# A change to a kernel

A Trainium2 kernel in raw Bass. Each change is traced through the code before it is run; then its result is given, and at the end why.

## The inputs

From the reference program:

~~~python
D_MODEL = 1024
BATCH = 1
SEQ = 256
DEPTH = 2
PLE_DIM = 256
MLA_HEADS = 8
MLA_NOPE = 64
MLA_ROPE = 32
MLA_V = 64
MLA_QK = MLA_NOPE + MLA_ROPE
MLA_Q_LORA = 384
MLA_KV_LORA = 128
ROPE_THETA = 10000.0
Q_BLOCK = 128
FNET_GROUPS = 4
GQA_Q_HEADS = 8
GQA_KV_HEADS = 2
GQA_GROUP = GQA_Q_HEADS // GQA_KV_HEADS
GQA_HEAD_DIM = 64
WINDOW = 128
WIN_BLOCK = 128
FFN_DIM = -(-8 * D_MODEL // (3 * 256)) * 256
RMS_EPS = 1e-6
IN_SPLITS = (MLA_Q_LORA, MLA_KV_LORA, MLA_ROPE,
             GQA_Q_HEADS * GQA_HEAD_DIM, GQA_KV_HEADS * GQA_HEAD_DIM, GQA_KV_HEADS * GQA_HEAD_DIM,
             D_MODEL, D_MODEL, D_MODEL)
IN_COLS = sum(IN_SPLITS)
N_HEADS = 16
HEAD_DIM = 64
ATTN_DIM = N_HEADS * HEAD_DIM
ROT_DIM = HEAD_DIM // 4
ROPE_THETA_2 = 500000.0
D_FF = 2816
FFN_RESIDUAL_WEIGHT = 0.5
N_A_LAYERS = DEPTH // 2
N_B_LAYERS = DEPTH - N_A_LAYERS
DILATION_PAIRS = ((128, 1), (512, 4), (2048, 16))
MOBA_BLOCK = 256
MOBA_TOPK = 3
MOBA_Q_CHUNK = 32
def setup_inputs(seed=0):
    out = dict(first_inputs(seed))
    for name, value in second_inputs(seed + 1).items():
        if name != "x":
            out[name + "_2"] = value
    return out
def setup_inputs(seed=0):
    import zlib
    import numpy as np
    out = dict(_drawn_inputs(seed))
    spreads = {}
    factors = {'mla_q_norm': 3.635,
     'gqa_sink': 5.743,
     'ffn1_norm_2': 8.0,
     'mix_norm_2': 8.0,
     'ffn2_norm_2': 8.0,
     'kv_norm_2': 8.0,
     'final_norm_2': 2.727}
    for name, (base, spread) in spreads.items():
        noise = np.random.default_rng([zlib.crc32(name.encode()), seed]).standard_normal(out[name].shape)
        drawn = base * np.exp(spread * noise) if base else spread * noise
        out[name] = __import__('jax').numpy.asarray(drawn.astype(out[name].dtype))
    for name, factor in factors.items():
        out[name] = (out[name] * factor).astype(out[name].dtype)
    return out
~~~

## The kernel

This version passes the check below. Parts that the changes do not touch are left out, as marked.

~~~python
import math
from collections import namedtuple
from contextlib import ExitStack
import numpy as np
import concourse.bass as bass
from concourse import mybir
P = 128
S = 256
T = S // P
D = 1024
DT = D // P
DEPTH = 2
PLE = 256
EPS = 1e-6
H1 = 8
NOPE, ROPE, VD = 64, 32, 64
QK = NOPE + ROPE
Q_LORA, KV_LORA = 384, 128
LORA = Q_LORA + KV_LORA
G_HD, G_KV = 64, 2
THETA1 = 10000.0
FGROUPS = 4
FW = D // FGROUPS
Z_SMALL = LORA + ROPE + H1 * G_HD + 2 * G_KV * G_HD
Z_QC = LORA + ROPE
Z_KC = Z_QC + H1 * G_HD
Z_VC = Z_KC + G_KV * G_HD
Z_CUTS = (0, 512, 1024, Z_SMALL)
FFN = 2816
CH = 256
NCH = FFN // CH
H2, HD2, ROT = 16, 64, 16
THETA2 = 500000.0
WINDOWS = ((128, 1), (512, 4), (2048, 16))
SLOTS = 3
UW = 2048
NYQ = FW // 2
FCOLS = FW + 2
BIG = 1e30
ANGLE_STEPS = 25
PART_STEPS = 6
F32 = mybir.dt.float32
F32R = mybir.dt.float32r
I32 = mybir.dt.int32
ALU = mybir.AluOpType
ACT = mybir.ActivationFunctionType
AX = mybir.AxisListType
U_Z, U_UQ, U_UKV, U_DFT = 0, 6, 8, 9
U_GATE_B, U_BR_B, U_GATE_A, U_BR_A, U_GATE_C, U_BR_C = 10, 14, 18, 22, 24, 28
U_OUT, U_PROJ, U_FFN, U_PGATE, UNITS1 = 30, 34, 35, 68, 72
UNITS_FFN = 3 * NCH
SPIN = "va"
def runs(*parts):
    return "".join(k * n for k, n in parts)
HALF1 = runs(("v", 6), ("a", 4), ("a", 2), ("v", 12), ("a", 4), ("v", 4), ("a", 2), ("v", 2),
             ("a", 2), ("v", 2), ("v", 2), ("a", 2), ("v", 2), ("a", 2))
HF_Z, HF_UQ, HF_UKV, HF_F, HF_GB, HF_BB, HF_GA, HF_BA, HF_GC, HF_BC, HF_OUT, HF_PROJ, HF_DOWN, HF_PG = (
    0, 6, 10, 12, 24, 28, 32, 34, 36, 38, 40, 42, 44, 46)
HALF2 = runs(("v", 2), ("a", 8), ("v", 2), ("v", 2), ("a", 2), ("v", 2), ("a", 6), ("v", 2), ("v", 2))
TURN1 = runs(("v", 4), ("v", 2), ("a", 2), ("v", 2), ("av", 4), ("a", 16), ("v", 2),
             ("v", 4), ("v", 4), ("v", 2), ("a", 2), ("v", 2), ("v", 4))
TN_MIX, TN_C, TN_QC, TN_KC, TN_Q, TN_K, TN_HEAD, TN_P, TN_MERGE, TN_FFN, TN_HID, TN_PLE = (
    0, 4, 6, 8, 10, 14, 18, 34, 36, 40, 44, 50)
TURNS_FFN = 3 * T
TURN_FFN2 = (("v", 4 + T), ("a", T), ("v", T))
TURN2 = runs(*TURN_FFN2, ("v", 4), ("a", 4), ("v", 4), ("a", 16), *TURN_FFN2, ("v", 4),
             *TURN_FFN2, ("v", 4), ("v", 4), ("a", 4), ("a", 16), *TURN_FFN2)
TURN_HI1 = runs(("1", 6), ("0", 28), ("1", 12), ("0", T), ("1", T), ("1", 4))
HI_FFN2 = (("1", 4 + T), ("0", T), ("1", T))
TURN_HI2 = runs(*HI_FFN2, ("1", 4), ("0", 24), *HI_FFN2, ("1", 4), *HI_FFN2, ("1", 4), ("0", 24), *HI_FFN2)
COLUMNS = NCH - 2
assert len(TURN_HI1) == len(TURN1) and len(TURN_HI2) == len(TURN2)
SCORE1 = runs(("a", H1), ("v", H1))
SCORE2 = runs(("v", 2 * H2))
CLASSES = {
    "half": (HALF1, HALF2),
    "turn": (TURN1, TURN2),
    "score": (SCORE1, SCORE2),
    "gu": ("v" * (2 * NCH), "v" * (2 * NCH * 4)),
    "pair": ("v" * H1, "v" * H2),
}
PROBS = 3
WARM_SHORT, WARM_LONG, WARM_START = 6, 3, 0
AHEAD_ONE, AHEAD_TWO = 6, 3
BASE = 1
BY_DMA = ("landed", "gain_in", "aux_in")
PER_LAYER = dict(
    landed=32 * UNITS1 // SLOTS, hi=UNITS1, lo=UNITS1,
    half_done=len(HALF1), turn_done=len(TURN1), score_done=2 * H1, gu_done=2 * NCH, pair_done=H1,
    half_hi=3 * FGROUPS, mirror_hi=FGROUPS, mirror_lo=FGROUPS, turn_hi=TURN_HI1.count("1"), pair_hi=H1,
    first_hi=2, squared=14, inverse=14, gain_in=48, aux_in=32, silu=2 * T + COLUMNS,
    inner_hi=COLUMNS, inner_lo=COLUMNS, times=2 * COLUMNS, low_half=2 * COLUMNS, spread=T,
    h_ready=6, c_ready=2, x_ready=6, e_ready=2, merged=2,
    q_ready=1, k_ready=1, kc_ready=1, shift=2 * H1, expd=H1, probs=2 * H1, alibi=H1,
    v_link=40, g_link=15, trig=1,
)
for _c, (_one, _) in CLASSES.items():
    for _e in SPIN:
        PER_LAYER[f"{_c}_read_{_e}"] = _one.count(_e)
PER_CHUNK = dict(landed=32, hi=3, lo=3, used=2, gu_done=2, gu_read_v=2, silu=1, inner_hi=1, inner_lo=1,
                 times=2, low_half=2)
def unit_ends():
    used = 0
    def plain(n):
        nonlocal used
        out = [("used", used + i + 1) for i in range(n)]
        used += n
        return out
    def wide(units, hf):
        return [*plain(units - 1), ("half_done", hf + 2)]
    def ffn(gu, hf):
        out = [*plain(1), ("gu_done", gu + 2)]
        for c in range(1, NCH):
            out += [*plain(1), ("gu_done", gu + 2 * c + 2), *plain(1)]
        return [*out, ("half_done", hf + 2)]
    one = []
    for c in range(3):
        one += [*plain(1), ("half_done", HF_Z + 2 * c + 2)]
    one += [("half_done", HF_UQ + 2), ("half_done", HF_UQ + 4), ("half_done", HF_UKV + 2)]
    one += [("half_done", HF_F + 3 * FGROUPS)]
    for c in range(4):
        one += [*plain(1), ("half_done", HF_GB + 2 * c + 2)]
    for units, hf in ((4, HF_GA), (2, HF_BA), (4, HF_GC), (2, HF_BC),
                      (4, HF_OUT), (1, HF_PROJ)):
        one += wide(units, hf)
    one += ffn(0, HF_DOWN) + wide(4, HF_PG)
    assert len(one) == UNITS1
    per_layer, used = used, 0
    def values(hf):
        return [*wide(2, hf), *wide(2, hf + 2)]
    two = ffn(0, 0) + wide(4, 2) + wide(4, 4) + values(6) + wide(4, 10)
    two += ffn(2 * NCH, 12) + wide(4, 14) + ffn(4 * NCH, 16)
    two += wide(4, 18) + values(20) + wide(4, 24) + ffn(6 * NCH, 26)
    return one, two, per_layer
ENDS1, ENDS2, PER_LAYER["used"] = unit_ends()
class Ready:
    def __init__(self, before=None, amid=None, rest=None, seam=False, rows_first=False):
        self.before = before or (lambda t, kt: None)
        self.amid = amid or (lambda t, kt: None)
# ... lines 140 to 144 left out
class Place:
# ... lines 146 to 148 left out
    def at(self, name, n):
        key = {"landed": "landed", "gain_in": "gain_in"}.get(name.rstrip("0123456789"), name)
        per = PER_LAYER[key]
        if self.layer is None:
            v = DEPTH * per + n
        elif n >= 0:
            v = self.layer * per + n
        else:
            assert DEPTH == 2
            v = self.layer * (per + n)
        if self.chunk is not None:
            v = v + self.chunk * PER_CHUNK[key]
        return v if key in BY_DMA else v + BASE
    def read(self, cls, k):
        one, two = CLASSES[cls]
# ... lines 164 to 169 left out
    def end_of(self, u):
        if self.layer is None and u >= 0:
            return ENDS2[u]
        if u >= UNITS1:
            name, n = ENDS1[u - UNITS1]
            assert ENDS1[u - UNITS1] == ENDS2[u - UNITS1]
# ... lines 176 to 180 left out
def two_blocks(nc, A, out):
    ctx = ExitStack()
    with ctx:
# ... lines 184 to 205 left out
        mask = sb("mask", [P, T, S])
# ... lines 207 to 267 left out
        df = dist_at[:, 2 * S:4 * S].rearrange("p (t n) -> p t n", t=T)
# ... lines 269 to 273 left out
        def sem(name):
            if name not in sems:
                sems[name] = ctx.enter_context(nc.semaphore(name))
            return sems[name]
        counted = [sem(name) for name in PER_LAYER if name not in BY_DMA]
        landed = [sem(f"landed{s}") for s in range(SLOTS)]
        s_in = {n: sem(f"in_{n}") for n in ("x0", "x1", "gain", "pos", "const", "mask", "out", "out_r")}
        s_setup = sem("setup")
        s_setup_g = sem("setup_g")
        s_parts = sem("parts")
# ... lines 284 to 306 left out
        def _(sp):
            w = Place()
            def load(u, parts):
                sp.wait_ge(sem("lo"), w.at("lo", u - SLOTS + 1))
                assert len(parts) == 2
                for dst, src in parts:
                    sp.dma_start(dst, src).then_inc(landed[u % SLOTS], 16)
            def block(name, li, k0, kts, n0, cols):
                src = A[name][bass.ds(li, 1), k0 * P:(k0 + kts) * P, n0:n0 + cols]
                return src.rearrange("a (k p) n -> p (a k) n", p=P)
            def wide(u, name, li, k0, n0=0):
                v = u_view(raw, u, 2, D)
                load(u, [(v[:, k:k + 1, :], block(name, li, k0 + k, 1, n0, D)) for k in range(2)])
            def ffn_units(u, names, li):
                wg, wu, wd = names
                def gu(u, k0, n0):
                    v = raw[:, u % SLOTS, :].rearrange("p (k g n) -> p k g n", k=4, g=2)
                    parts = []
                    for g, name in enumerate((wg, wu)):
                        src = A[name][bass.ds(li, 1), k0 * P:(k0 + 4) * P, bass.ds(n0, CH)]
                        parts.append((v[:, :, g, :], src.rearrange("a (k p) n -> p (a k) n", p=P)))
                    load(u, parts)
                def down(u, row0):
                    v = u_view(raw, u, 2, D)
                    parts = []
                    for k in range(2):
                        src = A[wd][bass.ds(li, 1), bass.ds(row0 + k * P, P), :]
                        parts.append((v[:, k, :], src.rearrange("a p n -> p (a n)")))
                    load(u, parts)
# ... lines 336 to 352 left out
            with sp.Fori(0, DEPTH) as li:
                w.layer = li
                for c in range(3):
                    n0, cols = Z_CUTS[c], Z_CUTS[c + 1] - Z_CUTS[c]
                    for j in range(2):
                        v = u_view(raw, 2 * c + j, 4, cols)
                        load(2 * c + j, [(v[:, k:k + 2, :], block("w_in", li, 4 * j + k, 2, n0, cols)) for k in (0, 2)])
                for j in range(2):
                    cols = H1 * QK // 2
                    v = u_view(raw, U_UQ + j, 3, cols)
                    load(U_UQ + j, [(v[:, 0:2, :], block("w_uq", li, 0, 2, j * cols, cols)),
                                    (v[:, 2:3, :], block("w_uq", li, 2, 1, j * cols, cols))])
                v = u_view(raw, U_UKV, 1, D)
                load(U_UKV, [(v[:, :, n:n + 512], block("w_ukv", li, 0, 1, n, 512)) for n in (0, 512)])
                v = u_view(raw, U_DFT, 2, 3 * FCOLS)
                load(U_DFT, [(v[:, k, :], A["dft"][k * P:(k + 1) * P, :]) for k in range(2)])
                for u0, name, first in ((U_GATE_B, "w_in", Z_SMALL + D), (U_BR_B, "w_branch_b", 0)):
                    for u in range(4):
                        v = u_view(raw, u0 + u, 4, D // 2)
                        load(u0 + u, [(v[:, k:k + 2, :], block(name, li, 4 * (u % 2) + k, 2,
                                                              first + u // 2 * (D // 2), D // 2))
                                      for k in (0, 2)])
                for u0, g0, br, name, tiles in ((U_GATE_A, 0, U_BR_A, "w_branch_a", 4),
                                                (U_GATE_C, 2, U_BR_C, "w_branch_c", 4)):
                    for j in range(4):
                        wide(u0 + j, "w_in", li, 2 * j, Z_SMALL + g0 * D)
                    for j in range(tiles // 2):
                        wide(br + j, name, li, 2 * j)
                for j in range(4):
                    wide(U_OUT + j, "w_out", li, 2 * j)
                wide(U_PROJ, "w_ple_proj", li, 0)
                ffn_units(U_FFN, ("w_ffn_gate", "w_ffn_up", "w_ffn_down"), li)
                for j in range(4):
                    wide(U_PGATE + j, "w_ple_gate", li, 2 * j)
# ... lines 387 to 431 left out
        def _(pe):
# ... lines 433 to 446 left out
            def product(parts, start, stop, weights_lo=None, amid=None, rows_lo=None, rows_first=False, half=None):
                def by_lo_weights(last_pass):
                    if weights_lo is not None:
                        weights_lo()
                    for i, (outs, hi, lo, whs, wls) in enumerate(parts):
                        if amid is not None:
                            amid(i)
                        for o, a in zip(outs, wls):
                            last = nc.tensor.matmul(o, hi, a, start=False,
                                                    stop=last_pass and stop and i == len(parts) - 1)
                    return last
                def by_lo_rows(last_pass):
                    if rows_lo is not None:
                        rows_lo()
                    for i, (outs, hi, lo, whs, wls) in enumerate(parts):
                        for o, a in zip(outs, whs):
                            last = nc.tensor.matmul(o, lo, a, start=False,
                                                    stop=last_pass and stop and i == len(parts) - 1)
                    return last
                for i, (outs, hi, lo, whs, wls) in enumerate(parts):
                    if half is not None and 2 * i == len(parts):
# ... lines 468 to 475 left out
            def unit_product(u, t, kt, parts, start, stop, ready=None, by_halves=False):
                ready = ready or AT_ONCE
                if t == 0:
                    if by_halves:
                        pe.wait_ge(sem("first_hi"), w.at("first_hi", u + 1))
# ... lines 481 to 485 left out
                return product(parts, start, stop,
# ... lines 487 to 539 left out
            def ffn(u, gu, tn, hf, ready, between=None, by_columns=False):
# ... lines 541 to 604 left out
                def inner_there(c):
                    pe.wait_ge(sem("inner_lo"), w.at("inner_lo", nth * COLUMNS + c))
# ... lines 607 to 649 left out
                with pe.Fori(0, COLUMNS - 1) as i:
# ... lines 651 to 733 left out
            def attend_beside(heads, others, singles):
                n = len(heads)
                assert len(others) == n
# ... lines 737 to 750 left out
            def layer1():
# ... lines 752 to 811 left out
                def over_tokens(g):
# ... lines 813 to 819 left out
                    parts = []
                    for t in range(T):
                        for part, c0 in ((0, FCOLS), (1, 2 * FCOLS)):
                            a = part * P
                            parts.append(([bank[:, 0:FCOLS]], fa_hi[:, t, a:a + P], fa_lo[:, t, a:a + P],
                                          [dh[:, t, c0:c0 + FCOLS]], [dl[:, t, c0:c0 + FCOLS]]))
                    product(parts, True, True, rows_lo=width_lo_there)
# ... lines 827 to 891 left out
                pe.wait_ge(sem("aux_in"), w.at("aux_in", 32))
# ... lines 893 to 931 left out
            for li in range(DEPTH):
                w.layer = li
# ... lines 934 to 1070 left out
        def stat_of(w, n):
            return n % PER_LAYER["squared"] if w.layer is not None else n
# ... lines 1073 to 1078 left out
        def _(act):
            w = Place()
            done = [0]
            def split(n, halves=False):
                for _ in range(n):
# ... lines 1084 to 1093 left out
                    if in_two:
                        nc.scalar.activation(whi[:, u % SLOTS, 0:half], raw[:, u % SLOTS, 0:half], ACT.Copy)\
                            .then_inc(sem("first_hi"), 1)
# ... lines 1097 to 1117 left out
            def square(n, src, scale=None):
                words = src.shape[-1]
                act.wait_ge(sem("squared"), w.at("squared", n))
                nc.scalar.activation(junk[:, 0:words], src, ACT.Square, scale=scale or float(words) ** -0.5,
                                     accum_out=stat[:, stat_of(w, n), 0:1])\
                    .then_inc(sem("squared"), 1)
            def inverse_there(n):
                act.wait_ge(sem("inverse"), w.at("inverse", n + 1))
            def ffn(gu, tn, norm, between=None):
                nth = gu // (2 * NCH)
                scale_row, _, up_sum = scale_places(w)
                def silu(gu, t):
                    act.wait_ge(sem("gu_done"), w.at("gu_done", gu + t + 1))
                    nc.scalar.activation(hid[:, t, :], ps[:, t, 0:CH], ACT.Silu, scale=scale_of(w, norm + t))\
                        .then_inc(sem("silu"), 1)
                def columns_silu(n):
                    act.wait_ge(sem("times"), w.at("times", nth * 2 * COLUMNS + n))
                    nc.scalar.activation(hid[:, :, :], hid[:, :, :], ACT.Silu).then_inc(sem("silu"), 1)
                def columns_hi(n):
                    act.wait_ge(sem("times"), w.at("times", nth * 2 * COLUMNS + n))
                    nc.scalar.activation(hid_hi[:, :, :], hid[:, :, :], ACT.Copy).then_inc(sem("inner_hi"), 1)
                def inner_there(c):
                    act.wait_ge(sem("inner_lo"), w.at("inner_lo", nth * COLUMNS + c))
# ... lines 1141 to 1145 left out
                silu(gu, 0)
# ... lines 1147 to 1151 left out
                silu(gu, 1)
# ... lines 1153 to 1157 left out
                with act.Fori(0, COLUMNS) as i:
# ... lines 1159 to 1170 left out
                done[0] += 3 * (COLUMNS - 1)
                gu, tn = gu + 2 * (NCH - 1), tn + 2 * T
                inner_there(COLUMNS)
                silu(gu, 0)
                split(1)
                turned_hi(tn, tail[:, 0, :, 0:P], CH // P)
                silu(gu, 1)
# ... lines 1178 to 1390 left out
            with act.Fori(0, DEPTH) as li:
                w.layer = li
                done[0] = SLOTS + 1
                layer1()
                assert done[0] == UNITS1 + SLOTS + 1, done
# ... lines 1396 to 1494 left out
            for c in range(2):
                cols = slice(c * 512, (c + 1) * 512)
                act.wait_ge(s_end_added, c + 1)
                if c == 0:
                    act.wait_ge(sem("squared"), w.at("squared", n))
                where = stat[:, stat_of(w, n if c == 0 else n - T), 0:1]
                nc.scalar.activation(junk[:, cols], xs[:, 1, cols], ACT.Square, scale=float(D) ** -0.5,
                                     accum_out=where).then_inc(sem("squared") if c == 0 else s_end_squared, 1)
# ... lines 1503 to 1509 left out
        def _(dve):
# ... lines 1511 to 1517 left out
            def split(n):
                for _ in range(n):
# ... lines 1520 to 1524 left out
                    nc.vector.tensor_tensor(wlo[:, u % SLOTS, 0:words], raw[:, u % SLOTS, 0:words],
                                            whi[:, u % SLOTS, 0:words].bitcast(F32), ALU.subtract)\
                        .then_inc(sem("lo"), 1)
                    done[0] += 1
            def rest(dst, src, hi):
                return nc.vector.tensor_tensor(dst, src, hi.bitcast(F32), ALU.subtract)
# ... lines 1531 to 1551 left out
            def scaled(n, g, dst, src, cols=None):
                dve.wait_ge(sem("inverse"), w.at("inverse", n + 1))
                dve.wait_ge(sem(f"gain_in{g % 2}"), w.at(f"gain_in{g % 2}", 16 * ((g + 1) // 2)))
                row = gains[:, g % 2, :] if cols is None else gains[:, g % 2, cols[0]:cols[1]]
                return nc.vector.scalar_tensor_tensor(dst, src, stat[:, stat_of(w, n), 1:2], row,
                                                      ALU.mult, ALU.mult)
            def gained(g, dst, src):
                dve.wait_ge(sem(f"gain_in{g % 2}"), w.at(f"gain_in{g % 2}", 16 * ((g + 1) // 2)))
                return nc.vector.tensor_tensor(dst, src, gains[:, g % 2, :], ALU.mult)
            def inverse_there(n):
                dve.wait_ge(sem("inverse"), w.at("inverse", n + 1))
            def ffn(gu, tn, norm, share, first=None, then=None):
                nth = gu // (2 * NCH)
                scale_row, diagonal, up_sum = scale_places(w)
                def spread_scale(t):
                    inverse_there(norm + t)
                    nc.vector.tensor_scalar(diagonal[:, t, :], ident[:, :], scale_of(w, norm + t), None, ALU.mult)\
                        .then_inc(sem("spread"), 1)
                def silu_there(n):
                    dve.wait_ge(sem("silu"), w.at("silu", nth * (2 * T + COLUMNS) + n))
                def times_up(t, n):
                    silu_there(n)
                    nc.vector.tensor_tensor(hid[:, t, :], ps[:, t, CH:2 * CH], hid[:, t, :], ALU.mult)\
                        .then_inc(sem("gu_read_v"), 1)
                def add_low(n, dst, g):
                    dve.wait_ge(sem("low_half"), w.at("low_half", nth * 2 * COLUMNS + n))
                    nc.vector.tensor_tensor(dst[:, :, :], ps[:, 2 * g:2 * g + 2, 0:S], dst[:, :, :], ALU.add)\
                        .then_inc(sem("gu_read_v"), 1)
                    dve.wait_ge(sem("gu_read_v"), w.at("gu_read_v", gu + T + n))
                def gate_columns():
                    add_low(1, hid, 0)
                    rows = scale_row.unsqueeze(1).to_broadcast([P, CH // P, S])
                    nc.vector.tensor_tensor(hid[:, :, :], hid[:, :, :], rows, ALU.mult).then_inc(sem("times"), 1)
                def up_columns():
                    add_low(2, up_sum, 1)
                    silu_there(T + 1)
                    nc.vector.tensor_tensor(hid[:, :, :], up_sum[:, :, :], hid[:, :, :], ALU.mult)\
                        .then_inc(sem("times"), 1)
                def columns_lo():
                    dve.wait_ge(sem("inner_hi"), w.at("inner_hi", nth * COLUMNS + 1))
# ... lines 1592 to 1605 left out
                for t in range(T):
                    nc.vector.tensor_scalar(fold[:, t:t + 1], scale_of(w, norm + t), share, None, ALU.mult)
                with dve.Fori(0, COLUMNS) as i:
# ... lines 1609 to 1616 left out
                done[0] += 3 * (COLUMNS - 1)
                tn += 2 * T
                times_up(0, T + COLUMNS + 1)
                split(1)
                turned_part(tn, 0, tail[:, 1], tail[:, 0])
                times_up(1, T + COLUMNS + 2)
# ... lines 1623 to 1629 left out
            def shifts(i, add=None, scale=1.0, sink_h=None, causal=False):
                mx, nm, _, _, _ = soft_of(i)
                dve.wait_ge(sem("score_done"), w.at("score_done", i + 1))
                if add is None:
                    link(nc.vector.tensor_reduce(mx, ps[:, i % 2, :].rearrange("p (t n) -> p t n", t=T),
                                                 AX.X, ALU.max))
                    nc.vector.tensor_scalar(nm, mx, -scale, None, ALU.mult).then_inc(sem("shift"), 1)
# ... lines 1637 to 1640 left out
                if sink_h is None:
                    for t in range(T):
                        cols = (t + 1) * P if causal else S
                        last = nc.vector.tensor_tensor_reduce(
                            out=prob[:, i % PROBS, t, 0:cols], in0=ps[:, i % 2, t * S:t * S + cols],
                            in1=add[:, t, 0:cols], scale=-scale, scalar=3e38, op0=ALU.add, op1=ALU.min,
# ... lines 1647 to 1649 left out
                for t in range(T):
                    cols = (t + 1) * P if causal else S
                    last = nc.vector.tensor_tensor_reduce(
                        out=prob[:, i % PROBS, t, 0:cols], in0=ps[:, i % 2, t * S:t * S + cols],
                        in1=add[:, t, 0:cols], scale=scale, scalar=-3e38, op0=ALU.add, op1=ALU.max,
# ... lines 1655 to 1658 left out
                nc.vector.tensor_scalar(nm, mx, sink[:, sink_h:sink_h + 1], -1.0, ALU.max, ALU.mult)\
                    .then_inc(sem("shift"), 1)
            def normalise(i, ready, with_sink=False, causal=False):
                _, _, sm, rs, es = soft_of(i)
                dve.wait_ge(sem(ready[0]), w.at(*ready))
                if with_sink:
                    link(nc.vector.tensor_tensor(sm, sm, es, ALU.add))
                link(nc.vector.reciprocal(rs, sm))
                for t in range(T):
                    cols = (t + 1) * P if causal else S
                    last = nc.vector.tensor_scalar(prob[:, i % PROBS, t, 0:cols], prob[:, i % PROBS, t, 0:cols],
                                                   rs[:, t:t + 1], None, ALU.mult)
# ... lines 1671 to 1675 left out
            def residual(n, g, hf, t):
# ... lines 1677 to 1679 left out
                nc.vector.tensor_tensor(xs[:, t, :], xs[:, t, :], ht[:, t, :], ALU.add)\
                    .then_inc(sem("x_ready"), 1)
            def gained_half(n, g, hf, t, norm):
                dve.wait_ge(sem("squared"), w.at("squared", n + 1))
                dve.wait_ge(sem(f"gain_in{g % 2}"), w.at(f"gain_in{g % 2}", 16 * ((g + 1) // 2)))
                nc.vector.scalar_tensor_tensor(ht[:, t, :], half_bank(hf, 2), scale_of(w, norm), gains[:, g % 2, :],
                                               ALU.mult, ALU.mult).then_inc(sem("half_read_v"), 1)
            def add_inverse(n, hf, t):
# ... lines 1688 to 1690 left out
                nc.vector.scalar_tensor_tensor(xs[:, t, :], ht[:, t, :], stat[:, stat_of(w, n), 1:2], xs[:, t, :],
                                               ALU.mult, ALU.add).then_inc(sem("x_ready"), 1)
# ... lines 1693 to 1695 left out
            def layer1():
                nonlocal half_hi
                half_hi = 0
                def z_half(c, t):
                    hf = HF_Z + 2 * c + t
                    n0, cols = Z_CUTS[c], Z_CUTS[c + 1] - Z_CUTS[c]
                    half_there(hf)
                    if c == 0:
                        inverse_there(t)
                    nc.vector.tensor_scalar(zs[:, t, n0:n0 + cols], half_bank(hf, 2)[:, c % 2 * 512:c % 2 * 512 + cols],
                                            scale_of(w, t), None, ALU.mult)\
                        .then_inc(sem("half_read_v"), 1)
                def rotate_keys():
                    r = ROPE // 2
                    shape = [P, T, 1, r]
                    _, name, k = w.read("half", HF_Z + 5)
                    dve.wait_ge(sem(name), w.at(name, k))
                    dve.wait_ge(sem("trig"), w.at("trig", 1))
                    x, y = (zs[:, :, LORA + n * r:LORA + (n + 1) * r].unsqueeze(2) for n in range(2))
                    c, s = (cs1[:, n].unsqueeze(2).to_broadcast(shape) for n in range(2))
                    a, b, c_, d = (hid[:, 0, n * T * r:(n + 1) * T * r].rearrange("p (t h f) -> p t h f", t=T, h=1)
                                   for n in range(4))
                    nc.vector.tensor_tensor(a, x, c, ALU.mult)
                    nc.vector.tensor_tensor(b, y, s, ALU.mult)
                    nc.vector.tensor_tensor(c_, x, s, ALU.mult)
                    link(nc.vector.tensor_tensor(d, y, c, ALU.mult))
                    full = [P, T, H1, r]
                    nc.vector.tensor_tensor(kfull[:, :, :, NOPE:NOPE + r], a.to_broadcast(full),
                                            b.to_broadcast(full), ALU.subtract)
                    nc.vector.tensor_tensor(kfull[:, :, :, NOPE + r:QK], c_.to_broadcast(full),
                                            d.to_broadcast(full), ALU.add).then_inc(sem("k_ready"), 1)
                z_half(0, 0)
                split(1)
                z_half(0, 1)
                for t in range(T):
                    scaled(2 + 2 * t, 1, zs[:, t, 0:Q_LORA], zs[:, t, 0:Q_LORA], (0, Q_LORA))
                    scaled(3 + 2 * t, 1, zs[:, t, Q_LORA:LORA], zs[:, t, Q_LORA:LORA], (Q_LORA, LORA))\
                        .then_inc(sem("c_ready"), 1)
                split(1)
                z_half(1, 0)
                split(1)
                z_half(1, 1)
                split(1)
                z_half(2, 0)
                for t in range(T):
                    at = (slice(None), slice(None), slice(t * P, (t + 1) * P))
                    turned_lo(TN_C + t, co_lo[at], co_hi[at])
                split(1)
                z_half(2, 1)
                split(1)
                rotate_keys()
                split(1)
                for t in range(T):
                    turned_copy(TN_KC + t, kcT[:, :, t * P:(t + 1) * P], 2)
                split(1)
                def width_lo(g):
                    nonlocal half_hi
                    for t in range(T):
                        half_hi += 1
                        dve.wait_ge(sem("half_hi"), w.at("half_hi", half_hi))
                        nc.vector.scalar_tensor_tensor(fa_lo[:, t, 0:FCOLS], half_bank(HF_F + 3 * g + t)[:, 0:FCOLS],
                                                       scale_of(w, t), fa_hi[:, t, 0:FCOLS].bitcast(F32),
                                                       ALU.mult, ALU.subtract)\
                            .then_inc(sem("half_read_v"), 1)
                def tokens_lo(g):
                    nonlocal half_hi
                    half_hi += 1
                    dve.wait_ge(sem("half_hi"), w.at("half_hi", half_hi))
                    bank = half_bank(HF_F + 3 * g + 2)
                    rest(four_lo[:, 2 * g + 1, :], bank[:, S:0:-1], four_hi[:, 2 * g + 1, :])\
                        .then_inc(sem("mirror_lo"), 1)
                    rest(four_lo[:, 2 * g, :], bank[:, 0:S], four_hi[:, 2 * g, :])
                    dve.wait_ge(sem("mirror_lo"), w.at("mirror_lo", g + 1))
                    rest(four_lo[0:1, 2 * g + 1, :], bank[0:1, S:2 * S], four_hi[0:1, 2 * g + 1, :])\
                        .then_inc(sem("half_read_v"), 1)
                width_lo(0)
                for k, dst in ((TN_Q, qT), (TN_K, kT)):
                    for g in range(2):
                        turned_copy(k + 2 * g + 1, dst[0:QK, 4 * g:4 * g + 4, P:S], 4, QK, 2 * g + 1)
                heads = 2 * H1
                late = [False]
                def head_shifts(i):
                    if i < H1:
                        shifts(i, scale=float(QK) ** -0.5)
                    elif i < heads:
                        if i == H1:
                            dve.wait_ge(sem("aux_in"), w.at("aux_in", 16))
                        dve.wait_ge(sem("alibi"), w.at("alibi", i - H1 + 1))
                        shifts(i, add=alibi[:, i % 2], scale=float(G_HD) ** -0.5, sink_h=i - H1)
                    if late[0]:
                        split(1)
                        late[0] = False
                    if i < heads:
                        normalise(i, ("score_read_a", i + 1) if i < H1 else ("expd", i - H1 + 1), i >= H1)
                def other(x):
                    if x < 2 * FGROUPS - 1:
                        if x % 2:
                            width_lo((x + 1) // 2)
                        else:
# ... lines 1795 to 1803 left out
                def times_gate(dst, t, n0, n1, gate_hf, src):
                    _, name, k = w.read("half", gate_hf)
                    dve.wait_ge(sem(name), w.at(name, k))
                    nc.vector.tensor_tensor(dst[:, t, n0:n1], gate[:, t, n0:n1], src, ALU.mult)\
# ... lines 1808 to 1822 left out
                def add_branch(t, gate_hf, hf, ready):
# ... lines 1824 to 1827 left out
                    nc.vector.tensor_tensor(ht[:, t, :], ht[:, t, :], gate[:, t, :], ALU.add)\
# ... lines 1829 to 1864 left out
                def embed(t):
                    _, name, k = w.read("half", HF_PG + t)
                    dve.wait_ge(sem(name), w.at(name, k))
                    nc.vector.tensor_tensor(eb[:, t, :], eb[:, t, :], gate[:, t, :], ALU.mult)\
                        .then_inc(sem("e_ready"), 1)
                def embed_rows(t):
                    dve.wait_ge(sem("e_ready"), w.at("e_ready", t + 1))
                    nc.vector.tensor_tensor(eg[:, t, :], eb[:, t, :], row_next[:, :], ALU.mult)\
                        .then_inc(sem("v_link"), 1)
                    links[0] += 1
                def next_row(n, t):
                    dve.wait_ge(sem("v_link"), w.at("v_link", links[0]))
                    inverse_there(n)
                    nc.vector.scalar_tensor_tensor(ht[:, t, :], eg[:, t, :], stat[:, stat_of(w, n), 1:2], xg[:, t, :],
                                                   ALU.mult, ALU.add).then_inc(sem("h_ready"), 1)
                def add_embedded(n, t):
                    link(scaled(n, 5, eb[:, t, :], eb[:, t, :]))
                    nc.vector.tensor_tensor(xs[:, t, :], xs[:, t, :], eb[:, t, :], ALU.add)\
# ... lines 1883 to 1888 left out
                nc.vector.tensor_tensor(row_next[:, :], gains[:, 0, :], gains[:, 1, :], ALU.mult)\
# ... lines 1890 to 1913 left out
            for g, done_part in enumerate((s_turned, sem("h_ready"))):
                dve.wait_ge(sem("turn_done"), w.at("turn_done", TN_MIX + g + 1))
                cols = first_col[:, 4 * g:4 * g + 4].unsqueeze(2).to_broadcast([P, 4, P])
                nc.vector.tensor_tensor(first[g], ps[:, 2 + g, :].rearrange("p (j c) -> p j c", j=4), cols, ALU.mult)\
# ... lines 1918 to 1923 left out
            def first_lo(u):
                for words, there in ((slice(0, UW // 2), "first_hi"), (slice(UW // 2, UW), "hi")):
                    dve.wait_ge(sem(there), w.at(there, u + 1))
                    last = nc.vector.tensor_tensor(wlo[:, u, words], raw[:, u, words],
                                                   whi[:, u, words].bitcast(F32), ALU.subtract)
# ... lines 1929 to 1935 left out
            nc.vector.tensor_tensor(ht[:, 1, :], xs[:, 1, :], first_row, ALU.mult).then_inc(sem("h_ready"), 1)
            turned_rows_lo(TN_MIX, 1)
            n_parts = [0]
            def parts(ins):
                ins.then_inc(s_parts, 1)
                n_parts[0] += 1
            dve.wait_ge(s_in["pos"], 48)
            dve.wait_ge(s_posk, 16)
            for src, dst in ((posk[:, :], ki), (posq[:, :], posi)):
                parts(nc.vector.tensor_scalar(dst[:, 0, :], src, 12, None, ALU.arith_shift_right))
                parts(nc.vector.tensor_scalar(dst[:, 1, :], src, 4095, None, ALU.bitwise_and))
            dve.wait_ge(s_parts, n_parts[0])
            parts(nc.vector.tensor_copy(kf, ki))
            parts(nc.vector.tensor_copy(posf[:, 1:3, :], posi[:, :, :]))
            assert n_parts[0] == PART_STEPS
            split(1)
            with dve.Fori(0, DEPTH) as li:
                w.layer = li
                done[0], links[0], hi_n[0] = SLOTS, 0, 2 * T
                layer1()
                assert done[0] == UNITS1 + SLOTS, done
                assert links[0] == PER_LAYER["v_link"], links
                assert hi_n[0] == PER_LAYER["turn_hi"] + 2 * T, hi_n
# ... lines 1959 to 1967 left out
            def add_tile(t, scale):
                half_there(hf + t)
                if scale is None:
                    nc.vector.tensor_tensor(xs[:, t, :], xs[:, t, :], half_bank(hf + t, 2), ALU.add)\
                        .then_inc(sem("half_read_v"), 1)
                else:
                    nc.vector.scalar_tensor_tensor(xs[:, t, :], half_bank(hf + t, 2), fold[:, t:t + 1], xs[:, t, :],
                                                   ALU.mult, ALU.add).then_inc(sem("half_read_v"), 1)
# ... lines 1976 to 2004 left out
            def attend(sc, mask_n):
                nonlocal tn
                dve.wait_ge(s_in["mask"], 16 * mask_n)
                for i in range(H2):
                    head_turns[sc + i] = tn + i
                for s in range(H2 + 3):
                    if 1 <= s <= H2 and s % 2 == 0:
                        normalise(sc + s - 1, ("expd", sc + s), causal=True)
                    if s < H2:
                        shifts(sc + s, add=mask, scale=float(HD2) ** -0.5, causal=True)
# ... lines 2015 to 2053 left out
            for c, there in ((0, s_end_left), (1, None)):
# ... lines 2055 to 2059 left out
                nc.vector.scalar_tensor_tensor(xs[:, 1, cols], ps[:, 6 + c, :], fold[:, 1:2], xs[:, 1, cols],
                                               ALU.mult, ALU.add).then_inc(s_end_added, 1)
                dve.wait_ge(s_end_added, c + 1)
                nc.vector.tensor_tensor(ht[:, 1, cols], xs[:, 1, cols], gains[:, g % 2, cols], ALU.mult)\
# ... lines 2064 to 2066 left out
            nc.vector.tensor_scalar(ht[:, 1, 0:512], ht[:, 1, 0:512], stat[:, stat_of(w, n + 1), 1:2], None, ALU.mult)\
                .then_inc(sem("result"), 1)
        @blk.gpsimd
        def _(pool):
            w = Place()
            links = [0]
            def link(ins):
                ins.then_inc(sem("g_link"), 1)
                links[0] += 1
                pool.wait_ge(sem("g_link"), w.at("g_link", links[0]))
            def inverse(n):
                pool.wait_ge(sem("squared"), w.at("squared", n + 1))
                c = stat_of(w, n)
                link(nc.gpsimd.tensor_tensor(stat[:, c, 1:2], stat[:, c, 0:1], eps[:, :], ALU.add))
                nc.gpsimd.tensor_tensor(stat[:, c, 1:2], stat[:, c, 1:2], half_pow[:, :], ALU.pow)\
                    .then_inc(sem("inverse"), 1)
            def load_gain(row, slot, after=None):
                if after is not None:
                    pool.wait_ge(sem(after[0]), w.at(*after))
                pool.dma_start(gains[:, slot, :], A["gains"][bass.ds(row, 1), :].partition_broadcast(P)
                               .rearrange("p a n -> p (a n)")).then_inc(sem(f"gain_in{slot}"), 16)
            def rotate(src, dst, c, s, n_heads, half, ready):
                tiles = src[0].shape[1]
                words = tiles * n_heads * half
                flat = alibi[:, :, :, :].rearrange("p a t n -> p (a t n)")
                prod = [flat[:, k * words:(k + 1) * words].rearrange("p (t h c) -> p t h c", t=tiles, h=n_heads)
                        for k in range(4)]
                shape = [P, tiles, n_heads, half]
                cb = c.unsqueeze(2).to_broadcast(shape)
                sb_ = s.unsqueeze(2).to_broadcast(shape)
                for k, (x, y) in enumerate(((src[0], cb), (src[1], sb_), (src[0], sb_), (src[1], cb))):
                    last = nc.gpsimd.tensor_tensor(prod[k], x, y, ALU.mult)
                link(last)
                a, b, c_, d = prod
                if dst[0].shape[2] != n_heads:
                    a, b, c_, d = (q.to_broadcast(list(dst[0].shape)) for q in prod)
                for t in range(tiles):
                    nc.gpsimd.tensor_tensor(dst[0][:, t], a[:, t], b[:, t], ALU.subtract)
                    last = nc.gpsimd.tensor_tensor(dst[1][:, t], c_[:, t], d[:, t], ALU.add)
                last.then_inc(sem(ready), 1)
            def distances():
                n_parts = [PART_STEPS]
                def parts(ins):
                    ins.then_inc(s_parts, 1)
                    n_parts[0] += 1
                pool.wait_ge(s_parts, PART_STEPS)
                for t in range(T):
                    parts(nc.gpsimd.tensor_scalar(mask[:, t, :], kf[:, 0, :], posf[:, 1, t:t + 1], 4096.0,
                                                  ALU.subtract, ALU.mult))
                    parts(nc.gpsimd.tensor_scalar(df[:, t, :], kf[:, 1, :], posf[:, 2, t:t + 1], None, ALU.subtract))
                pool.wait_ge(s_parts, n_parts[0])
                for t in range(T):
# ... lines 2119 to 2132 stand in the diff
                                              base=0, pattern=[[1, S]], channel_multiplier=-1))
            def layer1(li):
                for t in range(T):
                    inverse(2 + 2 * t)
                    inverse(3 + 2 * t)
                if li == 0:
                    distances()
                pool.wait_ge(sem("pair_done"), w.at("pair_done", 0))
                pool.dma_start(sink[:, :], A["gqa_sink"][bass.ds(li, 1), :].partition_broadcast(P)
                               .rearrange("p a n -> p (a n)")).then_inc(sem("aux_in"), 16)
                load_gain(li * 6 + 2, 0, ("h_ready", 2))
                pool.wait_ge(sem("half_read_v"), w.at("half_read_v", HF_Z + 6))
                load_gain(li * 6 + 3, 1, ("c_ready", 2))
                nc.gpsimd.tensor_copy(vc[:, :, :], zs[:, :, Z_VC:Z_SMALL])
                nc.gpsimd.tensor_copy(kswap[:, :, 0:G_HD], zs[:, :, Z_KC + G_HD:Z_VC])
                nc.gpsimd.tensor_copy(kswap[:, :, G_HD:2 * G_HD], zs[:, :, Z_KC:Z_KC + G_HD])\
                    .then_inc(sem("kc_ready"), 1)
                r = ROPE // 2
                pool.wait_ge(sem("half_read_a"), w.at("half_read_a", 4))
                pool.wait_ge(sem("trig"), w.at("trig", 1))
# ... lines 2153 to 2158 stand in the diff
                    nc.gpsimd.tensor_tensor(alibi[:, i % 2], mask[:, :, :],
                                            slopes[:, i:i + 1].unsqueeze(2).to_broadcast([P, T, S]),
                                            ALU.mult).then_inc(sem("alibi"), 1)
                pool.wait_ge(sem("pair_done"), w.at("pair_done", H1))
                pool.dma_start(probT[:, 0, :, :], A["p"][bass.ds(li, 1), 0, :, :]
                               .rearrange("a (t p) n -> p (a t) n", p=P)).then_inc(sem("aux_in"), 16)
                for n in range(6, 10):
                    inverse(n)
                load_gain(li * 6 + 4, 0, ("x_ready", 2))
                load_gain(li * 6 + 5, 1, ("h_ready", 6))
                for n in range(10, 12):
                    inverse(n)
                load_gain(li * 6 + 6, 0, ("x_ready", 4))
                for n in range(12, 15):
                    inverse(n)
                load_gain(li * 6 + 7, 1, ("x_ready", 6))
                inverse(15)
            n_setup = [0]
            def setup(ins):
                ins.then_inc(s_setup_g, 1)
                n_setup[0] += 1
                pool.wait_ge(s_setup_g, n_setup[0])
            nc.gpsimd.memset(half_pow[:, :], -0.5)
            nc.gpsimd.memset(eps[:, :], EPS)
            nc.gpsimd.memset(one_row, 1.0)
            nc.gpsimd.memset(ones[:, :], 1.0)
            for i in range(H1):
                last = nc.gpsimd.memset(slopes[:, i:i + 1], -2.0 ** (-8.0 * (i + 1) / H1) * float(G_HD) ** 0.5)
            last.then_inc(s_ident, 1)
            setup(nc.gpsimd.memset(ident[:, :], 0.0))
            nc.gpsimd.affine_select(out=ident[:, :], in_=ident[:, :], compare_op=ALU.not_equal, fill=1.0,
                                    base=0, pattern=[[-1, P]], channel_multiplier=1).then_inc(s_ident, 1)
            pool.wait_ge(s_ident, 2)
            w.layer = 0
            inverse(0)
            n_table = [0]
            def table(ins):
                ins.then_inc(s_setup, 1)
                n_table[0] += 1
                pool.wait_ge(s_setup, n_table[0])
            pool.wait_ge(s_in["pos"], 48)
            words = T * (ROPE // 2)
            angle, turns_, near, whole = (hid[:, 0, n * words:(n + 1) * words].rearrange("p (t f) -> p t f", t=T)
                                   for n in range(4))
            table(nc.gpsimd.tensor_copy(posf[:, 0, :], posq[:, :]))
            for t in range(T):
                table(nc.gpsimd.tensor_scalar(angle[:, t, :], freq[:, :], posf[:, 0, t:t + 1], None, ALU.mult))
# ... lines 2206 to 2210 left out
            for which in range(2):
                quarter = 0.25 if which == 0 else 0.0
                table(nc.gpsimd.tensor_scalar(turns_, angle, 1.0 / two_pi, quarter, ALU.mult, ALU.add))
                table(nc.gpsimd.tensor_scalar(turns_, turns_, magic, None, ALU.add))
                table(nc.gpsimd.tensor_scalar(turns_, turns_, magic, None, ALU.subtract))
                src = angle
                for part in (part1, part2, part3):
                    table(nc.gpsimd.tensor_scalar(whole, turns_, -part, None, ALU.mult))
                    table(nc.gpsimd.tensor_tensor(near, whole, src, ALU.add))
                    src = near
                table(nc.gpsimd.tensor_scalar(near, near, quarter * two_pi, 3.141592, ALU.add, ALU.min))
                table(nc.gpsimd.tensor_scalar(angles[:, which], near, -3.141592, None, ALU.max))
            assert n_table[0] == ANGLE_STEPS
            load_gain(1, 1)
            inverse(1)
            for li in range(DEPTH):
                w.layer = li
                links[0] = T
                layer1(li)
                assert links[0] == PER_LAYER["g_link"] + T, links
# ... lines 2231 to 2234 left out
            def norm_here():
                nonlocal n
                for t in range(T):
                    inverse(n + t)
# ... lines 2239 to 2249 left out
            def load_mask(k):
                pool.dma_start(mask[:, :, :], A["masks"][k, :, :].rearrange("(t p) n -> p t n", p=P))\
                    .then_inc(s_in["mask"], 16)
# ... lines 2253 to 2267 left out
            inverse(n)
            pool.wait_ge(sem("squared"), w.at("squared", n + 2))
            here, right = stat_of(w, n + 1), stat_of(w, n + 1 - T)
            link(nc.gpsimd.tensor_tensor(stat[:, here, 0:1], stat[:, here, 0:1], eps[:, :], ALU.add))
            pool.wait_ge(s_end_squared, 1)
            link(nc.gpsimd.tensor_tensor(stat[:, here, 1:2], stat[:, here, 0:1], stat[:, right, 0:1], ALU.add))
            nc.gpsimd.tensor_tensor(stat[:, here, 1:2], stat[:, here, 1:2], half_pow[:, :], ALU.pow)\
                .then_inc(sem("inverse"), 1)
# ... lines 2276 to 2335 left out
~~~

## The check

Each version is built for the chip and then run in the instruction-level simulator with its race detector on. The run must end, and the outputs must be finite and agree with the reference within bounds. A version can fail by a data race, a semaphore race, a deadlock, NaN or inf, wrong values, a read of memory that it has not written, or a refusal by the build. The simulator fills memory that was never written with NaN and refuses most reads of bytes that still belong to an earlier tile.

## Change 1, to the kernel above

~~~diff
--- before.py
+++ after.py
@@ -2119,14 +2119,9 @@
                     parts(nc.gpsimd.tensor_tensor(df[:, t, :], df[:, t, :], mask[:, t, :], ALU.add))
                 pool.wait_ge(s_parts, n_parts[0])
                 for t in range(T):
-                    parts(nc.gpsimd.tensor_scalar(mask[:, t, :], df[:, t, :], 0.0, None, ALU.max))
+                    parts(nc.gpsimd.tensor_scalar(mask[:, t, :], df[:, t, :], 0.0, None, ALU.abs_max))
                 pool.wait_ge(s_parts, n_parts[0])
-                for t in range(T):
-                    parts(nc.gpsimd.tensor_scalar(df[:, t, :], df[:, t, :], 0.0, None, ALU.min))
-                pool.wait_ge(s_parts, n_parts[0])
-                for t in range(T):
-                    parts(nc.gpsimd.tensor_tensor(mask[:, t, :], mask[:, t, :], df[:, t, :], ALU.subtract))
-                pool.wait_ge(s_parts, n_parts[0])
+            def future_far():
                 setup(nc.gpsimd.affine_select(out=mask[:, 0, :], in_=mask[:, 0, :], compare_op=ALU.is_ge, fill=BIG,
                                               base=P, pattern=[[-1, S]], channel_multiplier=1))
                 setup(nc.gpsimd.affine_select(out=mask[:, 1, :], in_=mask[:, 1, :], compare_op=ALU.is_ge, fill=BIG,
@@ -2153,6 +2148,8 @@
                 halves = (hq[:, :, :, NOPE:NOPE + r], hq[:, :, :, NOPE + r:QK])
                 rotate(halves, halves, cs1[:, 0], cs1[:, 1], H1, r, "q_ready")
                 pool.wait_ge(sem("q_ready"), w.at("q_ready", 1))
+                if li == 0:
+                    future_far()
                 for i in range(H1):
                     if i >= 2:
                         pool.wait_ge(sem("score_read_v"), w.at("score_read_v", i - 1))
~~~

### Trace

1. The diff, hunk by hunk.
 - Hunk 1a: the `mask` write from `df` changes its op from `ALU.max` to `ALU.abs_max` with 0.0.
 - Hunk 1b: the `df` min loop, the `mask` minus `df` loop and two `s_parts` waits go.
 - Hunk 1c: the two `affine_select` calls on `mask[:, 0]` and `mask[:, 1]`, with `setup` on `s_setup_g`, become `future_far()`.
 - Hunk 2: `future_far()` is called in `layer1` when `li == 0`, after the `q_ready` wait and before the alibi loop.

2. Does the arithmetic hold? Before, `mask = max(d,0) - min(d,0)`, which is |d|: for d = -37 it is 0 - (-37) = 37, for d = 5 it is 5 - 0 = 5. Now `abs_max` against 0.0 gives max(|d|, 0): 37 and 5. The differences are integers built as `(kf - posf)*4096` plus a low part, and both forms negate or pass them without a further rounding. Same values. The operands are SBUF tiles and an immediate, with the shape of the former `max`; no PSUM is touched. The Trainium skill does not list the ALU ops that GPSIMD accepts in `tensor_scalar`, so legality of this member is a residual risk. The kernel already uses `ALU.pow`, `max` and `min` on this engine.

3. Is the in-place chain still ordered? `mask` first holds the high part, read by `df = df + mask`. Then `pool.wait_ge(s_parts, n_parts[0])` precedes the `abs_max` write to `mask`. This closes both the read of `df` and the overwrite of `mask`. After the loop another `pool.wait_ge(s_parts, n_parts[0])` remains, so both `mask[:, 0]` and `mask[:, 1]` have landed before anything later on Pool.

4. Do the `s_parts` counts still agree? Pool starts at `PART_STEPS` = 6 and counts its own increments in the local `n_parts`, so removing four instructions lowers increments and waited values together. DVE waits at 4 before its last two, while Pool adds nothing until it has seen 6; no foreign increment can meet DVE's wait. The only printed constant for this semaphore is `PART_STEPS`, checked at DVE and unchanged. A wait by another engine on the old total is not in the printed lines.

5. Does anyone need the min-form of `df`, or the removed waits? The printed readers of `df` are the sum and the `mask` op. `df` is a view of `dist_at`, whose storage is in left-out lines. If that storage is reused later, its readers on Pool now finish earlier, and the surviving `s_parts` wait still stands before `kc_ready`, `q_ready` and `alibi`. So every later Pool signal still follows the last `df` access.

6. Is `future_far` bound properly? It is defined beside `distances` in the Pool body and uses `mask`, `BIG` and `setup`. `setup` and `n_setup` are assigned before `layer1(li)` runs, so the closure resolves. `parts`, local to `distances`, is not used in the moved lines.

7. Do the `s_setup_g` numbers hold? `setup(memset ident)` takes the count to 1 early. Apart from any left-out call, the two selects take it to 2 and 3, and each call waits for its own value. The order of `setup` calls on Pool is not altered by any printed one in between. `rotate` uses `link` on `g_link` instead, so `links[0] == PER_LAYER["g_link"] + T` still balances.

8. Is `mask` read before the far fill? The first printed reader is `alibi[:, i % 2] = mask * slopes`. For `li` = 0 and i = 0, the sequence is `q_ready` wait, select 0, wait, select 1, wait, multiply. The GPSIMD page of the Trainium skill warns that successive Pool instructions are no barrier between cores; the `setup` wait covers that. For i = 7 `mask` is unchanged, and for `li` = 1 it is filled already, so skipping the call is right. A second fill would be needless, and none occurs.

9. Does anything between the old and new place touch `mask`? The gap holds the `sink` DMA, gain loads, copies to `vc` and `kswap`, and `rotate`, whose products go to `alibi`. `mask` has its own `sb("mask", ...)`. `load_mask` comes only after both layers. Can the move stall a cycle? The selects wait on Pool work only, so `alibi` is late but not blocked.

10. Weighing: the riskiest new access is the late in-place select on `mask` ahead of the alibi multiply, closed by the `pool.wait_ge(s_setup_g, n_setup[0])` in `setup`. What remains is acceptance of `abs_max` on this engine and unseen waiters on `s_parts`. The forecast is a pass.

Verdict before the run: it passes the check (chance of passing: 88 in 100).

### Result

The version was refused by the build.

~~~text
AssertionError: tensor_scalar on nc.gpsimd: op0=abs_max and op1=bypass must each be one of bypass, add, subtract, mult, max, min, is_equal, is_gt, is_ge, is_le, is_lt, the Pool engine's TENSOR_SCALAR op set (neuron-cc: NCC_IXCG966 "Instruction engine check failed (Pool)"; a bit-vector op pair is a Vector-engine-only form there, NCC_IBIR766). not_equal and the bit-vector ops run on nc.vector.tensor_scalar; divide, pow, mod and abs_max on neither engine's tensor_scalar
  line 2069, in two_blocks: @blk.gpsimd
  line 2226, in _: layer1(li)
  line 2134, in layer1: distances()
  line 2122, in distances: parts(nc.gpsimd.tensor_scalar(mask[:, t, :], df[:, t, :], 0.0, None, ALU.abs_max))
~~~

## Trying a fix

Step 2 left the legality of `ALU.abs_max` open; the message settles it. `tensor_scalar` on `nc.gpsimd` accepts add, subtract, mult, max, min and some comparisons, and neither engine's `tensor_scalar` takes `abs_max`. Hunk 1a set this off in `distances()`, at line 2122. The kernel's `ALU.pow` is no precedent, since its printed uses are `tensor_tensor`. No other printed Pool `tensor_scalar` uses a refused op. A repair has to supply |d| from accepted ops. Two passes suffice: 2*max(d, 0) - d gives 10 - 5 = 5 for 5, and 0 + 37 = 37 for -37. The second pass reads the first's output, so a wait on `s_parts` must stand between them. This keeps the removed `min` pass out and `future_far()` in its new place.

~~~diff
--- before.py
+++ after.py
@@ -2120,5 +2120,8 @@
                 pool.wait_ge(s_parts, n_parts[0])
                 for t in range(T):
-                    parts(nc.gpsimd.tensor_scalar(mask[:, t, :], df[:, t, :], 0.0, None, ALU.abs_max))
+                    parts(nc.gpsimd.tensor_scalar(mask[:, t, :], df[:, t, :], 0.0, 2.0, ALU.max, ALU.mult))
+                pool.wait_ge(s_parts, n_parts[0])
+                for t in range(T):
+                    parts(nc.gpsimd.tensor_tensor(mask[:, t, :], mask[:, t, :], df[:, t, :], ALU.subtract))
                 pool.wait_ge(s_parts, n_parts[0])
             def future_far():
~~~

Both ops of the new `tensor_scalar` are in the message's list, and the subtract is the line the passing kernel had. Doubling and subtracting whole distances of this size is exact. The new wait orders the passes, and the surviving wait covers the result before `future_far()`. `n_parts` counts two more increments itself. What remains is an unseen waiter on the totals of `s_parts` or `s_setup_g`; a pass is likely. Chance of passing: 92 in 100.

The patched version passed the check.

The run confirms that the build accepts the max, mult and subtract form, and that the simulator passes it with `future_far()` in its new place; the patched version was not run on a chip. The patch cures the fault for the check. It gives up the single pass: two loops replace the kernel's three. No run tested the patch without its added `s_parts` wait, so no run shows that the wait must stand there. Of arithmetic the message lists only add, subtract and mult for this instruction; divide, pow and mod are refused.

## Why change 1 failed

An op has to belong to the set that the build allows for that instruction on that engine; here the message gives the set. The check acts while the kernel is being built, as `distances()` is traced from `layer1(li)`. Before the change, these lines spelled the absolute value with max and min, both in the set, and a subtract in `tensor_tensor`. Moving the same call to `nc.vector` would also be refused.

On a chip. The build refuses this version, so no program exists and nothing reaches a chip.

The trace in hindsight. Step 2 named the legality of the op as a residual risk and then leaned on "The kernel already uses `ALU.pow`, `max` and `min` on this engine." For `pow` that was use in a different instruction, so it was no evidence here. Every other printed Pool `tensor_scalar` uses only mult, add, subtract, min and max, and the old code spelled an absolute value over three loops. That showed the new member was untried in this instruction, though neither the kernel nor the trace prints the list.

Step 10 ranked the late select as the riskiest access, carried the risk of the op only as a remainder, and forecast a pass, which was false; the verdict still gave 88. The arithmetic of step 2 for the old form and the count in step 4, four `parts` calls removed, hold; what `abs_max` computes was never run. The run of the patched version showed no second fault, so the move of the far fill in steps 8 and 9 passed the check.

To carry over. When a change puts a new ALU op into a `tensor_scalar`, check that op against that instruction's own set on the engine that runs it; its use in `tensor_tensor` proves nothing. By this message `abs_max`, `pow`, `divide` and `mod` are in neither engine's `tensor_scalar`.
